# A change to a kernel

A Trainium2 kernel in raw Bass. Each change is traced through the code before it is run; then its result is given, and at the end why.

## The inputs

From the reference program:

~~~python
D_MODEL = 1024
BATCH = 1
SEQ = 128
DEPTH = 2
DEC_BATCH = 1
DEC_SEQ = 256
PAST_LEN = 128
GRID_W = 64
N_MOD = 6
EPS = 1e-6
POOL_WIDTH = 256
POOL_GROUPS = 4
POOL_GROUP_CH = POOL_WIDTH // POOL_GROUPS
POOL_WINDOWS = (2, 4, 8, 16)
SSD_WIDTH = 256
SSD_HEAD_DIM = 64
SSD_HEADS = SSD_WIDTH // SSD_HEAD_DIM
SSD_GROUPS = 2
SSD_STATE = 128
SSD_CONV = 5
SSD_CHUNK = 128
SSD_CONV_CH = SSD_WIDTH + 2 * SSD_GROUPS * SSD_STATE
ATT_HEADS = 4
ATT_HEAD_DIM = 64
ATT_QK = 2 * ATT_HEAD_DIM
ATT_V = 2 * ATT_HEAD_DIM
ATT_WIDTH = ATT_HEADS * ATT_V
Q_BLOCK = 128
ROPE_THETA = 10000.0
MIX_WIDTH = POOL_WIDTH + SSD_WIDTH + ATT_WIDTH
IN_COLS = POOL_WIDTH + SSD_WIDTH + SSD_CONV_CH + 2 * SSD_HEADS + 2 * ATT_HEADS * ATT_QK + ATT_HEADS * ATT_V
PEER_HEADS = 8
PEER_KEYS = 128
PEER_EXPERTS = PEER_KEYS * PEER_KEYS
PEER_TOPK = 16
PEER_QDIM = 256
PEER_HALF = PEER_QDIM // 2
PEER_BLOCK = 128
kernel_name = "hybrid_pool_ssd_diffattn_peer_dit_step"
~~~

The reference program's inputs, by name, type and shape:

~~~text
x_prompt: float32 [1, 128, 1024]
x_sample: float32 [1, 256, 1024]
cache_attn_k: float32 [1, 2, 128, 4, 128]
cache_attn_v: float32 [1, 2, 128, 4, 128]
state_ssd_fwd: float32 [1, 2, 4, 64, 128]
state_ssd_bwd: float32 [1, 2, 4, 64, 128]
c: float32 [1, 1024]
c_ctx: float32 [1024]
mod_w: float32 [2, 1024, 6144]
mod_b: float32 [2, 6144]
norm1_w: float32 [2, 1024]
norm2_w: float32 [2, 1024]
w_in: float32 [2, 1024, 2824]
pool_w: float32 [2, 4, 64, 64]
pool_scale: float32 [2, 256]
ssd_conv_w: float32 [2, 768, 5]
ssd_conv_b: float32 [2, 768]
ssd_A_log: float32 [2, 2, 4]
ssd_dt_bias: float32 [2, 2, 4]
ssd_D: float32 [2, 2, 4]
ssd_norm_w: float32 [2, 256]
attn_lambda: float32 [2, 4, 64]
attn_subln_w: float32 [2, 128]
w_out: float32 [2, 1024, 1024]
peer_wq: float32 [2, 1024, 2048]
peer_keys: float32 [2, 2, 8, 128, 128]
peer_u: float32 [2, 16384, 1024]
peer_v: float32 [2, 16384, 1024]
final_norm_w: float32 [1024]
~~~

## The kernel

This version passes the check below. Parts that the changes do not touch are left out, as marked.

~~~python
from contextlib import ExitStack
import numpy as np
import concourse.bass as bass
from concourse import mybir
ALU = mybir.AluOpType
ACT = mybir.ActivationFunctionType
F32 = mybir.dt.float32
U32 = mybir.dt.uint32
AX_X = mybir.AxisListType.X
P = 128
D = 1024
DB = D // P
DEPTH = 2
EPS = 1e-6
POOL_WINDOWS = (2, 4, 8, 16)
GRID_W = 64
SSD_HEADS = 4
CONV_BLOCKS = 6
TAPS = 5
ATT_HEADS = 4
ATT_SCALE = 64 ** -0.5
PEER_HEADS = 8
TOPK = 16
EXPERTS = 128 * 128
PICKS = PEER_HEADS * TOPK
CHUNK = 512
BANKS = 4
RING = 10
UNIT = 4
LOT = 64
SHARE = 16
QUAD = 32
LAG = 19
GAP = 3
CELLS = ((0, 1, 16), (1, 1, 8), (2, 2, 5), (4, 4, 3), (8, 8, 1))
PACKED = sum(rows * columns for _, rows, columns in CELLS)
NEG = -1e30
RANK = 1024.0
LOWEST = -3.0e38
STEPS = 2 * DEPTH
W_SLOTS = 2
W_PLACES = 5
MOD_ROWS = 62
MOD_SUMS = {"first": [(0, j) for j in (2, 3, 0, 1)], "second": [(0, j) for j in (4, 5, 8, 9, 6, 7)],
            "next": [(1, j) for j in (2, 3, 0, 1, 4, 5, 8, 9, 6, 7, 10, 11)], "last": [(0, 10), (0, 11)]}
MOD_SUM_OF = {which: name for name, members in MOD_SUMS.items() for which in members}
MOD_SCALES = {"first": (0,), "second": (1,), "next": (0, 1), "last": ()}
MOD_AT = {"cum": [(0, 4), (0, 5)], "summed": [(0, 8), (0, 9)], "states": [(0, 6)], "scanned": [(0, 7), (1, 2)],
          ("head", 0): [(1, 3)], ("head", 1): [(1, 0)], ("head", 2): [(1, 1)], "mid": [(1, 4), (1, 5), (1, 8)],
          ("choose", 0): [(1, 9)], ("choose", 1): [(1, 6)], ("choose", 2): [(1, 7)]}
MOD_BESIDE = {"cum": [(1, 10)], "summed": [(1, 11), (0, 10)], "states": [(0, 11)]}
def mod_at(*points):
    return [which for point in points for which in MOD_AT[point]]
MOD_EARLY = mod_at("cum", "summed", "states", "scanned", ("head", 0), ("head", 1), ("head", 2))
MOD_LATE = mod_at(*(("choose", i) for i in range(3)))
MOD_LAST = [which for point in ("cum", "summed", "states") for which in MOD_BESIDE[point]]
PARTS = ((0, 4), (4, 8))
W_IN = {"pz": (0, 512), "xb0": (512, 512), "xb1": (1024, 264), "q": (1288, 512), "k": (1800, 512), "v": (2312, 512)}
def shape_constants():
    j, i = np.arange(P)[:, None], np.arange(P)[None, :]
    parts = {
# ... lines 62 to 65 left out
        "iota": np.tile(RANK * np.arange(TOPK, dtype=np.float32), (P, 1)),
# ... lines 67 to 72 left out
    col = (n % GRID_W).astype(np.float32)[:, None] * inv.astype(np.float32)
# ... lines 74 to 78 left out
    parts["lam"] = np.tile(np.array([lam_init + [1.0 - x for x in lam_init]]), (P, 1))
    at, where = 0, {}
# ... lines 81 to 94 left out
    def __init__(self, sems, known):
        self.sems, self.known, self.reached, self.total = sems, known, {}, {}
    def mark(self, name, *key, n=1):
        self.total[name] = self.total.get(name, 0) + n
        self.reached[name, *key] = self.total[name]
        return self.sems[name], n
    def after(self, name, *key):
        if not self.known:
            return self.sems[name], 1
        return self.sems[name], self.known[name, *key]
EVENTS = """indexed consts_in x_in cond_in cond_ready par_in par_ready bias_in
norms_in mod_used mod_copied mod_whole cache_in init_in band_in keys_in newk newv states_out fw_in y_out
ss h1 rope conv_sum conv dt_abs dt_exp dt_sum dt_ln dta nacs decays rep E M xw enter yo_done silu_z y_n
par_lam lam mx aw o_n h2 x_mid topk_diff topk_exp picked act_done gelu vw acc_free x_new y_ready
pool_step act_step v_step sums o_done h_kept""".split()
def build_pass(nc, io, where, known):
    jobs, events = known or ({}, {})
    stack = ExitStack()
    with stack:
        def sb(name, cols, dt=F32, rows=P):
            return stack.enter_context(nc.sbuf_tensor(name, [rows, cols], dt))
        sems = {n: stack.enter_context(nc.semaphore(n)) for n in EVENTS}
        for n in range(BANKS):
            sems["psum_full", n] = stack.enter_context(nc.semaphore(f"psum_full{n}"))
            sems["psum_taken", n] = stack.enter_context(nc.semaphore(f"psum_taken{n}"))
        w_landed = [stack.enter_context(nc.semaphore(f"w_landed{n}")) for n in range(W_PLACES)]
        row_landed = [stack.enter_context(nc.semaphore(f"row_landed{n}")) for n in range(RING + W_SLOTS * DB * CHUNK // D + 33)]
        u_used = stack.enter_context(nc.semaphore("u_used"))
        v_used = stack.enter_context(nc.semaphore("v_used"))
        M = Marks(sems, events)
        mark, after = M.mark, M.after
# ... lines 126 to 129 left out
        mod_a, mod_b, mod_g1 = sb("mod_a", D), sb("mod_b", D), sb("mod_g1", D)
        mod_g2 = sb("mod_g2", D)
        wring = [sb(f"wring{n}", DB * CHUNK) for n in range(W_SLOTS)]
        ring = sb("ring", RING * D)
        rows = [ring[:, n * D:(n + 1) * D] for n in range(RING)]
        vw = [sb(f"vw{n}", SHARE * QUAD) for n in range(2)]
        work = sb("work", 18220)
        mod_rows = sb("mod_rows", CHUNK)
        mod_norm = [sb(f"mod_norm{n}", CHUNK) for n in range(2)]
        n_const = sum(n for _, n in where.values())
        const = sb("const", n_const)
        par = sb("par", 520)
        small = sb("small", 92)
# ... lines 143 to 147 left out
        psum = [stack.enter_context(nc.psum_tensor(f"psum{n}", [P, CHUNK], F32)) for n in range(BANKS)]
        acc = [stack.enter_context(nc.psum_tensor(f"acc{n}", [P, CHUNK], F32)) for n in range(2)]
        h_kept = stack.enter_context(nc.psum_tensor("h_kept", [P, D], F32))
        def c(name, a=0, n=None):
            at, size = where[name]
            return const[:, at + a:at + (size if n is None else a + n)]
        ident, ones = c("ident"), c("ones")
        tri = [c("tri", 0, P), c("tri", P, P)]
        mask = [c("mask", 0, P), c("mask", P, P)]
        def region(at, n):
            return work[:, at:at + n]
        class Layout:
            pass
        def blocks_of(at, b, n):
            return region(at, b * n).rearrange("p (b n) -> p b n", b=b)
        def latent_layout():
            L = Layout()
# ... lines 165 to 198 left out
        def context_layout(early):
            L = Layout()
# ... lines 201 to 232 left out
        rstd = small[:, 20:24]
# ... lines 234 to 239 left out
        columns = par[:, 30:41]
# ... lines 241 to 247 left out
        dta = par[:, 472:488]
        dt_end = par[:, 488:504]
        dt_tmp = par[:, 504:520]
        cond = sb("cond", DB * MOD_ROWS)
        cond3 = cond[:, :].rearrange("p (b m) -> p b m", b=DB)
        dt_u = par[:, 200:248]
        root, root_bits = sb("root", 8), sb("root_bits", 4, U32)
        def of_layer(layer):
            return slice(QUAD * layer, QUAD * layer + 24)
        def dots_at(k, t):
            return (sum(st.T for st in steps[:k]) + t) % 2 * PICKS
        vw_places = [held[:, :] for held in vw] + [region(16384 + i * CHUNK, CHUNK) for i in range(2)]
        def vw_of(k, t, q):
            return vw_places[q % (4 if k == STEPS - 1 else 2)]
        def job(pe, *key):
            n = len(numbers)
            numbers[key] = n
            if n >= BANKS:
                pe.wait_ge(sems["psum_taken", n % BANKS], n // BANKS)
            return psum[n % BANKS]
        def number(key):
            return jobs.get(key, 0)
        def bank(*key):
            return psum[number(key) % BANKS]
        def made(*key):
            n = numbers.get(key, number(key))
            return sems["psum_full", n % BANKS], 1
        def full(*key):
            return sems["psum_full", number(key) % BANKS], number(key) // BANKS + 1
        def take(*key):
            took.append(key)
            return sems["psum_taken", number(key) % BANKS], 1
        def taken(*key):
            return sems["psum_taken", number(key) % BANKS], number(key) // BANKS + 1
        class Step:
            def __init__(self, k):
                self.k, self.layer, self.s = k, k // 2, 1 - k % 2
                self.first = k % 2 == 0
                self.lat = self.s == 0
                self.T = 2 - self.s
                self.X = 2 * self.s
                self.N = P * self.T
                self.NK = self.N + (P if self.lat else 0)
                self.early = k == 1
                self.ahead = k == 3
                self.L = layouts[k]
        steps = [Step(k) for k in range(STEPS)]
        chunks = []
        for st in steps:
# ... lines 297 to 327 left out
        def chunk_used(n):
            key = chunks[n][1]
            return after("mod_used", *key[1:]) if key[0] == "mod" else full(*key)
        def chunk_line(*key):
            return w_places[w_place[chunk_no[key]]][:, 0:DB * W_IN.get(key[0], (0, CHUNK))[1]]
        def chunk(*key):
            return chunk_line(*key).rearrange("p (b n) -> p b n", b=DB)
        def chunk_landed(*key):
            n = chunk_no[key]
            return w_landed[w_place[n]], 16 * w_filled[n]
# ... lines 338 to 349 left out
        def spare(views, first, last):
            extra.append((range(len(slots), len(slots) + len(views)), first, last))
            slots.extend(views)
# ... lines 353 to 376 left out
        def norm_at(st, which):
            return 2 if st.early and which == 0 else 0
        def row(*key):
            n = row_no[key]
            return slots[slot_of[n]], row_landed[slot_of[n]], 16 * filled[n]
        block = stack.enter_context(nc.Block())
        @block.sync
        def _(sp):
            def load(dst, src, name, *key):
                sp.dma_start(dst, src).then_inc(*mark(name, *key, n=16))
            def load_chunk(*key):
                n = chunk_no[key]
                if w_before[n] is not None:
                    sp.wait_ge(*chunk_used(w_before[n]))
                kind = key[0]
                if kind == "mod":
                    src, at, width = io["mod_w"][key[1]], key[2] * CHUNK, CHUNK
                elif kind in ("wo", "wq"):
                    src, at, width = io["w_out" if kind == "wo" else "peer_wq"][key[1] // 2], key[2] * CHUNK, CHUNK
                else:
                    src, (at, width) = io["w_in"][key[1] // 2], W_IN[kind]
                sp.dma_start(chunk_line(*key), src[:, DB * at:DB * (at + width)]).then_inc(w_landed[w_place[n]], 16)
            def load_params(layer):
                if layer:
                    last = steps[2 * layer - 1]
                    sp.wait_ge(*taken("pm", last.k, 1))
                    sp.wait_ge(*taken("oT", last.k, last.T - 1))
                load(par[:, 0:456], io["params"][layer], "par_in", layer)
            def modulation(members):
                for which in members:
                    load_chunk("mod", *which)
            load(cond[:, :], io["cond"], "cond_in")
            load(const[:, :], io["const"], "consts_in")
            load(mod_rows[0:56, :], io["mod_bias"], "bias_in")
            modulation(MOD_SUMS["first"][:2])
            for n in range(2):
                load(mod_norm[n][0:56, :], io["mod_norms"][n], "norms_in")
            load(x[2][:, :], io["x_prompt"][0], "x_in", 2)
            for st in steps:
                k, layer = st.k, st.layer
                if st.first:
                    if k == 0:
                        modulation(MOD_SUMS["first"][2:])
                    load_chunk("q", k)
# ... lines 421 to 441 left out
                if st.lat:
# ... lines 443 to 448 left out
                    load(st.L.enter0, io["states"][layer], "init_in", layer)
                    sp.wait_ge(*full("pz", k, st.T - 1))
                    load(st.L.band, io["band_lat"], "band_in", k)
                    if k == 1:
# ... lines 453 to 464 left out
                if not st.lat:
                    sp.wait_ge(*taken("st", k))
                    for d, name in enumerate(("new_f", "new_b")):
                        sp.dma_start(io[name][0, layer].rearrange("(g h) p n -> (h p) g n", g=2),
                                     st.L.enter0[:, d * 256:(d + 1) * 256].rearrange("p (g n) -> p g n", g=2))\
                          .then_inc(*mark("states_out", layer, n=16))
                sp.wait_ge(*full("o", k, st.T - 1, ATT_HEADS - 1))
                load(st.L.keysT, io["peer_keys"][layer], "keys_in", k)
                for cc in range(4):
# ... lines 474 to 480 left out
            for st in steps[-2:]:
                if st.lat:
                    sp.wait_ge(*after("h2", st.k, st.T - 1))
                else:
                    sp.wait_ge(*after("act_done", st.k, 0, PICKS // LOT - 1))
# ... lines 486 to 496 left out
        def _(pool):
            for n, (kind, k, t, r) in enumerate(stream):
                col = (steps[k].X + t) * PICKS
                if kind == "u" and r == 0:
                    pool.wait_ge(*after("indexed", k, t, 0))
                if kind == "u" and k == 0 and r == PARTS[1][0] * TOPK:
                    pool.wait_ge(*after("indexed", k, t, 1))
                if kind == "v" and r == 0:
                    pool.wait_ge(*after("picked", k, t))
# ... lines 506 to 519 left out
        def _(pe):
            mm, tr = nc.tensor.matmul, nc.tensor.transpose
            def modulation(members):
                for layer, j in members:
                    whole = MOD_SUMS[MOD_SUM_OF[layer, j]]
                    pe.wait_ge(*chunk_landed("mod", layer, j))
                    w = chunk("mod", layer, j)
                    for b in range(DB):
                        g = b % 4 * QUAD
                        ins = mm(acc[layer][g:g + QUAD, :], cond3[:, b, 30 - 2 * j:62 - 2 * j], w[:, b, :],
                                 start=((layer, j) == whole[0] and b < 4), stop=((layer, j) == whole[-1] and b >= 4))
                    ins.then_inc(*mark("mod_used", layer, j))
            def modulation_beside(st, point):
                if st.k == 1:
                    modulation(MOD_BESIDE[point])
            def add_groups(name):
                layer = MOD_SUMS[name][0][0]
                p = job(pe, "modr", name)
                pe.wait_ge(*after("mod_copied", name))
                mm(p[QUAD * layer:QUAD * (layer + 1), :], c("quad"), mod_part[name], start=True, stop=True)\
                    .then_inc(*made("modr", name))
            def modulation_first():
                pe.wait_ge(*after("consts_in"))
                pe.wait_ge(*after("cond_ready"))
                modulation(MOD_SUMS["first"])
                add_groups("first")
            def widen(st, vec, name):
                for half in range(2):
                    p = job(pe, name, st.k, vec, half)
                    at = QUAD * st.layer + 2 * (2 * vec + half) + st.s
                    mm(p[:, :], ident[of_layer(st.layer), at:at + 1].broadcast_to([24, P]), mod_rows[of_layer(st.layer), :],
                       start=True, stop=True).then_inc(*made(name, st.k, vec, half))
            def widen_first(st):
                pe.wait_ge(*after("mod_whole", "next" if st.layer else "first"))
                widen(st, 1, "mod_a")
                widen(st, 0, "mod_b")
            def widen_second(st):
                pe.wait_ge(*after("mod_whole", "next" if st.layer else "second"))
                widen(st, 2, "mod_g1")
                widen(st, 4, "mod_a")
                widen(st, 3, "mod_b")
            def modulate_at(st, point):
                if st.k == 0:
                    modulation(MOD_AT.get(point, ()))
                    if point == ("head", 1):
                        add_groups("second")
            def turn_h(st, which, only=None):
                name = ("hT1", "hT2")[which]
                for t in range(st.T) if only is None else (only,):
                    pe.wait_ge(*after(("h1", "h2")[which], st.k, t))
                    for half in range(2):
                        p = job(pe, name, st.k, t, half)
                        for i in range(4):
                            b = 4 * half + i
                            ins = tr(p[:, i * P:(i + 1) * P], hn[st.X + t][:, b * P:(b + 1) * P], ident)
                        ins.then_inc(*made(name, st.k, t, half))
            def project(st, name, n, slot=0, key=None, only=None):
                k = st.k
                key = key or (name, k)
                pe.wait_ge(*chunk_landed(*key))
                w = chunk(*key)
                for t in range(st.T) if only is None else (only,):
                    jk = (name, k, t)
                    p = job(pe, *jk)
                    for b in range(DB):
                        ins = mm(p[:, 0:n], st.L.hT[0][:, b, t * P:(t + 1) * P], w[:, b, slot:slot + n],
                                 start=(b == 0), stop=(b == DB - 1))
                    ins.then_inc(*made(*jk))
            def conv_project(st, blocks, key):
                pe.wait_ge(*chunk_landed(*key))
                w = chunk(*key)
                for i, bb in enumerate(blocks):
                    p = job(pe, "xb", st.k, bb)
                    for b in range(DB):
                        ins = mm(p[:, 0:st.N], w[:, b, i * P:(i + 1) * P], st.L.hT[0][:, b, 0:st.N],
                                 start=(b == 0), stop=(b == DB - 1))
                    ins.then_inc(*made("xb", st.k, bb))
            def tile_ahead(st):
                widen_first(st)
                turn_h(st, 0, 0)
                pe.wait_ge(*taken("hT1", st.k, 0, 1))
                project(st, "q", CHUNK, only=0)
                project(st, "k", CHUNK, only=0)
            def opening(st):
                k, T = st.k, st.T
                behind = 1 if st.ahead else None
                yield "start"
                if not st.ahead:
                    widen_first(st)
                yield "h"
                turn_h(st, 0, behind)
                pe.wait_ge(*taken("hT1", k, T - 1, 1))
                project(st, "q", CHUNK, only=behind)
                yield ("in", 0)
                project(st, "k", CHUNK, only=behind)
                yield ("in", 1)
            def dense(st):
# ... lines 617 to 632 left out
                for t in range(T):
# ... lines 634 to 636 left out
                    ins = mm(p[:, o + 8:o + 16], ones, dta[:, 8 * t:8 * t + 8], start=True, stop=True)
                ins.then_inc(*made("cum", k))
                for t in range(T):
                    if st.lat:
# ... lines 641 to 643 left out
                    for side in range(2):
                        p = job(pe, "qkT", k, t, side)
                        for h in range(4):
                            at = side * 512 + h * P
                            ins = tr(p[:, h * P:(h + 1) * P], st.L.qk[t][:, at:at + P], ident)
                        ins.then_inc(*made("qkT", k, t, side))
                yield "conv"
                pe.wait_ge(*after("band_in", k))
                pe.wait_ge(*taken("pz", k, T - 1))
                for pair in range(2):
                    p = job(pe, "pl", k, pair)
                    for r in range(2):
                        g = 2 * pair + r
                        for ti in range(T):
                            ins = mm(p[64 * r:64 * r + 64, 0:N], st.L.pz[ti][:, g * 64:(g + 1) * 64],
                                     st.L.band[:, (g * T + ti) * N:(g * T + ti + 1) * N], start=(ti == 0), stop=(ti == T - 1))
                    ins.then_inc(*made("pl", k, pair))
                for pair in range(2):
                    p = job(pe, "pm", k, pair)
                    pe.wait_ge(*taken("pl", k, pair))
                    for r in range(2):
                        ins = mm(p[64 * r:64 * r + 64, 0:N], pool_w[64 * r:64 * r + 64, pair, :],
                                 st.L.pooledT[64 * r:64 * r + 64, pair, 0:N], start=True, stop=True)
                    ins.then_inc(*made("pm", k, pair))
                modulate_at(st, "summed")
                modulation_beside(st, "summed")
                pe.wait_ge(*after("conv", k))
                for t in range(T):
                    p = job(pe, "xbn", k, t)
                    for b in range(4):
                        ins = tr(p[:, b * P:(b + 1) * P], st.L.conv[:, b, t * P:(t + 1) * P], ident)
                    ins.then_inc(*made("xbn", k, t))
                p = job(pe, "st", k)
                for d in range(2):
# ... lines 678 to 733 left out
                def scores_of(t, h):
                    for m in range(2):
                        p = job(pe, "s", k, t, h, m)
                        mm(p[:, 0:st.NK], st.L.qT[64 * m:64 * m + 64, h, t * P:(t + 1) * P], st.L.kT[64 * m:64 * m + 64, h, 0:st.NK],
                           start=True, stop=True).then_inc(*made("s", k, t, h, m))
                def turn_o(t):
                    p = job(pe, "oT", k, t)
                    pe.wait_ge(*after("o_n", k, t))
                    for b in range(4):
                        ins = tr(p[:, b * P:(b + 1) * P], st.L.o_nat[t][:, b * P:(b + 1) * P], ident)
                    ins.then_inc(*made("oT", k, t))
# ... lines 745 to 785 left out
                def key_scores(t, i):
                    p = job(pe, "ps", k, t, i)
                    for j in range(4):
                        b = 4 * i + j
                        key = (b % 2) * PEER_HEADS + b // 2
                        ins = mm(p[:, j * P:(j + 1) * P], st.L.pqT[:, b, t * P:(t + 1) * P], st.L.keysT[:, key * P:(key + 1) * P],
                                 start=True, stop=True)
                    ins.then_inc(*made("ps", k, t, i))
                for b in range(16):
                    p = job(pe, "pq", k, b)
                    if b % 4 == 0:
                        pe.wait_ge(*chunk_landed("wq", k, b // 4))
                    for kb in range(DB):
                        ins = mm(p[:, 0:N], chunk("wq", k, b // 4)[:, kb, (b % 4) * P:(b % 4 + 1) * P], st.L.hT[1][:, kb, 0:N],
                                 start=(kb == 0), stop=(kb == DB - 1))
                    ins.then_inc(*made("pq", k, b))
                    if k == 0 and b == 7:
                        pe.wait_ge(*taken("pq", k, 7))
# ... lines 804 to 843 left out
        def _(act):
            A = nc.scalar.activation
            def copy_sum(name):
                members = MOD_SUMS[name]
                if name != "first":
                    act.wait_ge(*full("modr", list(MOD_SUMS)[list(MOD_SUMS).index(name) - 1]))
                act.wait_ge(*after("mod_used", *members[-1]))
                A(mod_part[name], acc[members[0][0]][:, :], ACT.Copy).then_inc(*mark("mod_copied", name))
            def widen(st, vec, name, dst):
                for half in range(2):
                    act.wait_ge(*full(name, st.k, vec, half))
                    ins = A(dst[:, half * CHUNK:(half + 1) * CHUNK], bank(name, st.k, vec, half)[:, :], ACT.Copy)
                    ins.then_inc(*take(name, st.k, vec, half))
            def widen_first(st):
                if st.k:
                    act.wait_ge(*after("h2", st.k - 1, steps[st.k - 1].T - 1))
                widen(st, 1, "mod_a", mod_a)
                widen(st, 0, "mod_b", mod_b)
            def widen_second(st):
                if st.k:
                    act.wait_ge(*after("x_mid", st.k - 1, steps[st.k - 1].T - 1))
                widen(st, 2, "mod_g1", mod_g1)
                act.wait_ge(*after("h1", st.k, st.T - 1))
                widen(st, 4, "mod_a", mod_a)
                widen(st, 3, "mod_b", mod_b)
            def modulation_first():
                copy_sum("first")
            def carry(dst, src, *key, scale=1.0):
                act.wait_ge(*full(*key))
                A(dst, src, ACT.Copy, scale=scale).then_inc(*take(*key))
            def square(st, which, only=None):
                for t in range(st.T) if only is None else (only,):
                    if which == 0:
                        if st.k == 0:
                            act.wait_ge(*after("x_in", 2))
                        elif st.k == 1:
                            act.wait_ge(*after("x_in", 1))
                        else:
                            act.wait_ge(*after("x_new", st.k - 2, t))
                    else:
                        act.wait_ge(*after("x_mid", st.k, t))
                    col = t + norm_at(st, which)
                    A(hn[st.X + t][:, :], x[st.X + t][:, :], ACT.Square, accum_out=ss[:, col:col + 1])\
                        .then_inc(*mark("ss", st.k, which, t))
            def turn_h(st, which, only=None):
                name = ("hT1", "hT2")[which]
                for t in range(st.T) if only is None else (only,):
                    for half in range(2):
                        carry(st.L.hT[which][:, 4 * half:4 * half + 4, t * P:(t + 1) * P],
                              bank(name, st.k, t, half)[:, :].rearrange("p (b n) -> p b n", b=4), name, st.k, t, half)
            def tile_ahead(st):
                square(st, 0, 0)
                widen_first(st)
                turn_h(st, 0, 0)
                act.wait_ge(*after("newv", st.layer))
                for name, where_to in (("q", 0), ("k", 512)):
                    carry(st.L.qk[0][:, where_to:where_to + 512], bank(name, st.k, 0)[:, :], name, st.k, 0)
            def opening(st):
                k, T = st.k, st.T
                square(st, 0, 1 if st.ahead else None)
                yield "start"
                if not st.ahead:
                    widen_first(st)
                yield "h"
                turn_h(st, 0, 1 if st.ahead else None)
                if k and st.lat:
                    act.wait_ge(*after("newv", st.layer))
                for name, where_to in (("q", 0), ("k", 512)):
                    for t in (1,) if st.ahead else range(T):
                        carry(st.L.qk[t][:, where_to:where_to + 512], bank(name, k, t)[:, :], name, k, t)
                    yield ("in", where_to // 512)
            def dense(st):
# ... lines 916 to 928 left out
                if st.first:
                    act.wait_ge(*after("par_in", st.layer))
                    A(a_log, a_log, ACT.Exp).then_inc(*mark("par_ready", st.layer))
                    act.wait_ge(*after("par_lam", st.layer))
                    A(dot2[:, 0:2], dot2[:, 0:2], ACT.Exp).then_inc(*mark("lam", st.layer))
                act.wait_ge(*after("dt_abs", k))
                A(dt_u[:, 0:8 * T], dt_u[:, 0:8 * T], ACT.Exp, scale=-1.0).then_inc(*mark("dt_exp", k))
                act.wait_ge(*after("dt_sum", k))
                A(dt_u[:, 32:32 + 8 * T], dt_u[:, 16:16 + 8 * T], ACT.Ln).then_inc(*mark("dt_ln", k))
# ... lines 938 to 963 left out
                for t in range(T):
# ... lines 965 to 967 left out
                    for d in range(2):
                        act.wait_ge(*full("seg", k, t, d))
                        if d == 0 and t:
                            act.wait_ge(*after("M", k, t - 1))
# ... lines 972 to 985 left out
                def exps(i):
                    t, h = heads[i]
                    act.wait_ge(*after("mx", k, t, h))
                    for m in range(2):
                        A(st.L.prob[i % 2][m][:, 0:st.NK], bank("s", k, t, h, m)[:, 0:st.NK], ACT.Exp,
                          bias=mx[i % 2][:, m:m + 1], scale=ATT_SCALE,
                          accum_out=sums[i % 2][:, m:m + 1]).then_inc(*take("s", k, t, h, m))
                def turn_o(t):
                    act.wait_ge(*full("oT", k, t))
                    A(st.L.catT[:, 4:8, t * P:(t + 1) * P], bank("oT", k, t)[:, :].rearrange("p (b n) -> p b n", b=4),
                      ACT.Copy, scale=subln_s).then_inc(*take("oT", k, t))
# ... lines 997 to 1036 left out
            def gather(kind, k, t, i):
                if kind == "s" and t == 0 and i == PICKS // SHARE - 1:
                    if k:
                        act.wait_ge(*after("x_new", k - 1, steps[k - 1].T - 1))
                    widen(steps[k], 5, "mod_g2", mod_g2)
                if kind != "g":
                    return
                at = dots_at(k, t) + i * LOT
                act.wait_ge(*after("act_done", k, t, i))
                A(dots[:, at:at + LOT], dots[:, at:at + LOT], ACT.Gelu_apprx_tanh).then_inc(*mark("gelu", k, t, i))
            act.wait_ge(*after("cond_in"))
            A(cond[:, :], cond[:, :], ACT.Silu).then_inc(*mark("cond_ready"))
            run_beside(steps, plans, modulation_first, opening, tile_ahead, dense, gather)
        @block.vector
        def _(dve):
            V = nc.vector
            done = [0]
            def d(ins):
                done[0] += 1
                ins.then_inc(sems["v_step"], 1)
            def settle():
                dve.wait_ge(sems["v_step"], done[0])
            def inverse_rms(out, sq, n):
                w = out.shape[1]
                mean, by = root[:, 0:w], root[:, 4:4 + w]
                d(V.tensor_scalar(mean, sq, 1.0 / n, EPS, ALU.mult, ALU.add))
                settle()
                d(V.tensor_single_scalar(root_bits[:, 0:w], mean.bitcast(U32), 1, ALU.logical_shift_right))
                settle()
                d(V.tensor_scalar(out.bitcast(U32), root_bits[:, 0:w], -1.0, float(0x5F3759DF), ALU.mult, ALU.add))
                settle()
                scale = 1.0
                for _ in range(3):
                    if w == 1:
                        d(V.scalar_tensor_tensor(by, out, mean, out, ALU.mult, ALU.mult))
                    else:
                        d(V.tensor_tensor(by, out, out, ALU.mult))
                        settle()
                        d(V.tensor_tensor(by, by, mean, ALU.mult))
                    settle()
                    d(V.scalar_tensor_tensor(out, by, 3.0 * scale * scale, out, ALU.subtract, ALU.mult))
                    settle()
                    scale *= -2.0 * scale * scale
                d(V.tensor_scalar(out, out, 1.0 / scale, None, ALU.mult))
                settle()
            def add_rows(name):
                layer = MOD_SUMS[name][0][0]
                lane = of_layer(layer)
                dve.wait_ge(*full("modr", name))
                V.tensor_tensor(mod_rows[lane, :], mod_rows[lane, :], bank("modr", name)[lane, :], ALU.add)\
                    .then_inc(*take("modr", name))
                dve.wait_ge(*taken("modr", name))
                for n in MOD_SCALES[name]:
                    ins = V.scalar_tensor_tensor(mod_rows[lane, :], mod_rows[lane, :], c("scales", n, 1)[lane, :],
                                                 mod_norm[n][lane, :], ALU.add, ALU.mult)
                    if n == MOD_SCALES[name][-1]:
                        ins.then_inc(*mark("mod_whole", name))
                        dve.wait_ge(*after("mod_whole", name))
                    else:
                        d(ins)
                        settle()
            def modulation_first():
                dve.wait_ge(*after("bias_in"))
                dve.wait_ge(*after("norms_in"))
                add_rows("first")
            def modulate(st, which, only=None):
                name = ("h1", "h2")[which]
                for t in range(st.T) if only is None else (only,):
                    dve.wait_ge(*after("ss", st.k, which, t))
                    col = t + norm_at(st, which)
                    inverse_rms(rstd[:, col:col + 1], ss[:, col:col + 1], D)
                    h = hn[st.X + t][:, :]
                    dve.wait_ge(*taken("mod_a", st.k, 4 if which else 1, 1))
                    d(V.scalar_tensor_tensor(h, x[st.X + t][:, :], rstd[:, col:col + 1], mod_a[:, :], ALU.mult, ALU.mult))
                    settle()
                    dve.wait_ge(*taken("mod_b", st.k, 3 if which else 0, 1))
                    V.tensor_tensor(h, h, mod_b[:, :], ALU.add).then_inc(*mark(name, st.k, t))
            def rounds(values, which, width, top, index, t, at):
                for r in range(2):
                    for b in which:
                        d(V.max(top[:, b * TOPK + 8 * r:b * TOPK + 8 * r + 8], values[:, b * width:(b + 1) * width]))
                    settle()
                    for b in which:
                        d(V.max_index(index[:, b * TOPK + 8 * r:b * TOPK + 8 * r + 8],
                                      top[:, b * TOPK + 8 * r:b * TOPK + 8 * r + 8], values[:, b * width:(b + 1) * width]))
                    settle()
                    if r == 0:
                        for b in which:
                            d(V.match_replace(values[:, b * width:(b + 1) * width], top[:, b * TOPK:b * TOPK + 8],
                                              values[:, b * width:(b + 1) * width], LOWEST))
                        settle()
                    yield ("choose", t, at + r)
            def regroup(make, to, at, n):
                for j in range(4):
                    for m in range(4):
                        make(to[QUAD * m:QUAD * (m + 1), at + j:at + n:4], j, m)
            def choose(st, t, part=None):
# ... lines 1134 to 1205 left out
                V.tensor_tensor(idx[:, at + picks.start:at + picks.stop], half_f[0], half_f[1], ALU.add)\
                    .then_inc(*mark("indexed", k, t, part or 0))
                dve.wait_ge(*after("indexed", k, t, part or 0))
                if part == 0:
                    return
# ... lines 1211 to 1226 left out
                dve.wait_ge(*after("picked", k, t))
                yield ("exp", t)
            def tile_ahead(st):
                modulate(st, 0, 0)
            def opening(st):
                yield "start"
                modulate(st, 0, 1 if st.ahead else None)
                yield "h"
                yield ("in", 0)
                yield ("in", 1)
            def dense(st):
                k, T, N = st.k, st.T, st.N
                yield ("in", 2)
# ... lines 1240 to 1258 left out
                if st.first:
                    dve.wait_ge(*after("par_in", st.layer))
                    pr = lam_in.rearrange("p (a b) -> p a b", a=4)
                    d(V.tensor_tensor_reduce(pr[:, 0, :], pr[:, 0, :], pr[:, 1, :], 1.0, 0.0, ALU.mult, ALU.add, dot2[:, 0:1]))
# ... lines 1263 to 1267 left out
                if st.first:
                    dve.wait_ge(*after("par_ready", st.layer))
                    d(V.tensor_scalar(a_log, a_log, -1.0, None, ALU.mult))
                    dve.wait_ge(*after("lam", st.layer))
# ... lines 1272 to 1350 left out
                    V.tensor_tensor(st.L.enter1, st.L.enter1, bank("st", k)[:, :], ALU.add).then_inc(*take("st", k))
# ... lines 1352 to 1405 left out
                def row_max(i):
                    t, h = heads[i]
                    for m in range(2):
                        dve.wait_ge(*full("s", k, t, h, m))
                        d(V.reduce_max(mx[i % 2][:, m:m + 1], bank("s", k, t, h, m)[:, 0:st.NK], AX_X))
                    settle()
                    V.tensor_scalar(mx[i % 2], mx[i % 2], -ATT_SCALE, None, ALU.mult).then_inc(*mark("mx", k, t, h))
                def weights_of(i):
                    t, h = heads[i]
                    for m in range(2):
                        dve.wait_ge(*taken("s", k, t, h, m))
                    sm = sums[i % 2]
                    d(V.reciprocal(sm, sm))
                    settle()
                    d(V.tensor_scalar(sm[:, 1:2], sm[:, 1:2], lam, None, ALU.mult))
                    p0, p1 = (st.L.prob[i % 2][m][:, 0:st.NK] for m in range(2))
                    d(V.tensor_scalar(p0, p0, sm[:, 0:1], None, ALU.mult))
                    settle()
                    V.scalar_tensor_tensor(p0, p1, sm[:, 1:2], p0, ALU.mult, ALU.add).then_inc(*mark("aw", k, t, h))
# ... lines 1425 to 1545 left out
def previous_tile(steps, k, t):
    if t:
        return k, t - 1
    return k - 1, steps[k - 1].T - 1
def pauses_of(st):
    T = st.T
# ... lines 1552 to 1570 left out
BESIDE_CHOICE = {("choose", 0, 0): "u0", ("choose", 0, 1): "u1", ("choose", 0, 2): "u2", ("choose", 0, 3): "u3",
                 ("choose", 0, 4): "u4", ("choose", 0, 6): "u5", ("choose", 0, 7): "u6"}
BESIDE_EARLY = {
    ("in", 2): "u7 u8", ("in", 3): "u9 u10", ("in", 4): "u11 u12", "dt": "u13",
    "conv": "u14", ("decay", 0): "u15", ("seg", 0): "g0 u16 u17", ("decay", 1): "w0 s0 s1 u18", ("seg", 1): "u19"}
BESIDE_LATENT = {
# ... lines 1577 to 1586 left out
BESIDE_OPENING = {"h": "u0 u1", ("in", 0): "u2 u3 u4", ("in", 1): "u5", ("in", 2): "u6 u7", ("in", 3): "u8 u9", ("in", 4): "u10"}
def beside_latent(st, early):
    texts = BESIDE_LATENT | BESIDE_EARLY if early else BESIDE_LATENT | BESIDE_OPENING | {"dt": "u11"}
    return {name: [(word[0], st.k, 0, int(word[1:])) for word in text.split()] for name, text in texts.items()}
def events_two(st):
    per, lots = PICKS // UNIT, LOT // UNIT
    at = {}
    def put(slot, rank, *event):
        at.setdefault(slot, []).append((rank, event))
    for t in range(st.T):
        first = t * per
        behind = first + LAG + t * GAP
# ... lines 1599 to 1608 left out
ROOM = 0.8
EARLY = 8
def spread(plan, names, events):
    whole, so_far, done = sum(w for _, w in names), 0.0, 0
    for name, weight in names:
        so_far += weight
        upto = int(len(events) * so_far / whole + 1e-6)
        plan.setdefault(name, [])
        plan[name] = plan[name] + events[done:upto]
        done = max(done, upto)
# ... lines 1619 to 1624 left out
        def part(first, last):
            return names[labels.index(first):labels.index(last) + 1]
# ... lines 1627 to 1645 left out
BEFORE = {("mid", 0): ("start",), ("wq", 0): ("h",), ("ps", 0): (("in", 0), ("in", 1))}
# ... lines 1647 to 1649 left out
        ahead = opening(following) if following and following.early else None
# ... lines 1651 to 1661 left out
        def beside(name):
            for event in plan.get(name, []):
                gather(*event)
# ... lines 1665 to 1673 left out
PLAIN = ["x_prompt", "x_sample", "cache_attn_v", "peer_u", "peer_v", "final_norm_w"]
def by_chunks(w, widths):
    at, parts = 0, []
    for width in widths:
        part = w[:, :, at:at + width].reshape(DEPTH, DB, P, width)
        parts.append(part.transpose(0, 2, 1, 3).reshape(DEPTH, P, DB * width))
        at += width
    return np.concatenate(parts, 2)
# ... lines 1682 to 1688 left out
    for layer in range(DEPTH):
# ... lines 1690 to 1704 left out
    def columns(at, a, n):
        params[:, :, at:at + n] = a.reshape(DEPTH, n, P).transpose(0, 2, 1)
    def same(at, a, n):
        params[:, :, at:at + n] = a.reshape(DEPTH, 1, n)
# ... lines 1709 to 1720 left out
OUTPUTS = {"y_prompt": (1, 128, 1024), "y_sample": (1, 256, 1024), "new_k": (1, DEPTH, 128, 4, 128),
           "new_v": (1, DEPTH, 128, 4, 128), "new_f": (1, DEPTH, 4, 64, 128), "new_b": (1, DEPTH, 4, 64, 128)}
def declare(nc, arrays):
    io = {name: nc.dram_tensor(name + "_in", a.shape, F32, kind="ExternalInput").ap() for name, a in arrays.items()}
    for name, shape in OUTPUTS.items():
        io[name] = nc.dram_tensor(name + "_out", shape, F32, kind="ExternalOutput").ap()
    for name in ("peer_u", "peer_v"):
        io[name] = io[name].rearrange("l e d -> (l e) d")
    return io
def kernel(**inputs):
    import concourse.bacc as bacc
    from concourse.bass_utils import run_bass_kernel_spmd
    where, const, band_lat, band_ctx = shape_constants()
    arrays = laid_out({name: np.asarray(a) for name, a in inputs.items()})
    arrays |= {"const": const, "band_lat": band_lat, "band_ctx": band_ctx}
    known = None
    for _ in range(2):
        nc = bacc.Bacc("TRN2", target_bir_lowering=False, num_devices=1)
        known = build_pass(nc, declare(nc, arrays), where, known)
    r = run_bass_kernel_spmd(nc, [{name + "_in": a for name, a in arrays.items()}], core_ids=[0]).results[0]
    return tuple(r[name + "_out"] for name in OUTPUTS)
~~~

## The check

Each version is built for the chip and then run in the instruction-level simulator with its race detector on. The run must end, and the outputs must be finite and agree with the reference within bounds. A version can fail by a data race, a semaphore race, a deadlock, NaN or inf, wrong values, a read of memory that it has not written, or a refusal by the build. The simulator fills memory that was never written with NaN and refuses most reads of bytes that still belong to an earlier tile.

## Change 1, to the kernel above

~~~diff
--- before.py
+++ after.py
@@ -102,7 +102,7 @@
         if not self.known:
             return self.sems[name], 1
         return self.sems[name], self.known[name, *key]
-EVENTS = """indexed consts_in x_in cond_in cond_ready par_in par_ready bias_in
+EVENTS = """indexed consts_in x_prompt_in x_in cond_in cond_ready par_in par_ready bias_in
 norms_in mod_used mod_copied mod_whole cache_in init_in band_in keys_in newk newv states_out fw_in y_out
 ss h1 rope conv_sum conv dt_abs dt_exp dt_sum dt_ln dta nacs decays rep E M xw enter yo_done silu_z y_n
 par_lam lam mx aw o_n h2 x_mid topk_diff topk_exp picked act_done gelu vw acc_free x_new y_ready
@@ -133,7 +133,7 @@
         ring = sb("ring", RING * D)
         rows = [ring[:, n * D:(n + 1) * D] for n in range(RING)]
         vw = [sb(f"vw{n}", SHARE * QUAD) for n in range(2)]
-        work = sb("work", 18220)
+        work = sb("work", 18200)
         mod_rows = sb("mod_rows", CHUNK)
         mod_norm = [sb(f"mod_norm{n}", CHUNK) for n in range(2)]
         n_const = sum(n for _, n in where.values())
@@ -251,9 +251,13 @@
         cond = sb("cond", DB * MOD_ROWS)
         cond3 = cond[:, :].rearrange("p (b m) -> p b m", b=DB)
         dt_u = par[:, 200:248]
+        columns_of = sb("columns_of", 32)
         root, root_bits = sb("root", 8), sb("root_bits", 4, U32)
         def of_layer(layer):
             return slice(QUAD * layer, QUAD * layer + 24)
+        def mod_column(st, vec, b):
+            at = b % 4 * 8 + 2 * (2 * vec + b // 4) + st.s
+            return columns_of[:, at:at + 1]
         def dots_at(k, t):
             return (sum(st.T for st in steps[:k]) + t) % 2 * PICKS
         vw_places = [held[:, :] for held in vw] + [region(16384 + i * CHUNK, CHUNK) for i in range(2)]
@@ -411,7 +415,7 @@
             modulation(MOD_SUMS["first"][:2])
             for n in range(2):
                 load(mod_norm[n][0:56, :], io["mod_norms"][n], "norms_in")
-            load(x[2][:, :], io["x_prompt"][0], "x_in", 2)
+            load(x[2][:, :], io["x_prompt"][0], "x_prompt_in")
             for st in steps:
                 k, layer = st.k, st.layer
                 if st.first:
@@ -542,6 +546,7 @@
                 pe.wait_ge(*after("consts_in"))
                 pe.wait_ge(*after("cond_ready"))
                 modulation(MOD_SUMS["first"])
+                turn_h(steps[0], 0)
                 add_groups("first")
             def widen(st, vec, name):
                 for half in range(2):
@@ -549,10 +554,13 @@
                     at = QUAD * st.layer + 2 * (2 * vec + half) + st.s
                     mm(p[:, :], ident[of_layer(st.layer), at:at + 1].broadcast_to([24, P]), mod_rows[of_layer(st.layer), :],
                        start=True, stop=True).then_inc(*made(name, st.k, vec, half))
-            def widen_first(st):
+            def turn_rows(st):
+                lane = slice(QUAD * st.layer, QUAD * st.layer + 8)
                 pe.wait_ge(*after("mod_whole", "next" if st.layer else "first"))
-                widen(st, 1, "mod_a")
-                widen(st, 0, "mod_b")
+                p = job(pe, "columns", st.layer)
+                for i in range(4):
+                    ins = tr(p[:, i * 8:(i + 1) * 8], mod_rows[lane, i * P:(i + 1) * P], ident[lane, lane])
+                ins.then_inc(*made("columns", st.layer))
             def widen_second(st):
                 pe.wait_ge(*after("mod_whole", "next" if st.layer else "second"))
                 widen(st, 2, "mod_g1")
@@ -595,7 +603,6 @@
                                  start=(b == 0), stop=(b == DB - 1))
                     ins.then_inc(*made("xb", st.k, bb))
             def tile_ahead(st):
-                widen_first(st)
                 turn_h(st, 0, 0)
                 pe.wait_ge(*taken("hT1", st.k, 0, 1))
                 project(st, "q", CHUNK, only=0)
@@ -604,10 +611,11 @@
                 k, T = st.k, st.T
                 behind = 1 if st.ahead else None
                 yield "start"
-                if not st.ahead:
-                    widen_first(st)
+                if st.first:
+                    turn_rows(st)
                 yield "h"
-                turn_h(st, 0, behind)
+                if k:
+                    turn_h(st, 0, behind)
                 pe.wait_ge(*taken("hT1", k, T - 1, 1))
                 project(st, "q", CHUNK, only=behind)
                 yield ("in", 0)
@@ -854,11 +862,6 @@
                     act.wait_ge(*full(name, st.k, vec, half))
                     ins = A(dst[:, half * CHUNK:(half + 1) * CHUNK], bank(name, st.k, vec, half)[:, :], ACT.Copy)
                     ins.then_inc(*take(name, st.k, vec, half))
-            def widen_first(st):
-                if st.k:
-                    act.wait_ge(*after("h2", st.k - 1, steps[st.k - 1].T - 1))
-                widen(st, 1, "mod_a", mod_a)
-                widen(st, 0, "mod_b", mod_b)
             def widen_second(st):
                 if st.k:
                     act.wait_ge(*after("x_mid", st.k - 1, steps[st.k - 1].T - 1))
@@ -867,6 +870,7 @@
                 widen(st, 4, "mod_a", mod_a)
                 widen(st, 3, "mod_b", mod_b)
             def modulation_first():
+                square(steps[0], 0)
                 copy_sum("first")
             def carry(dst, src, *key, scale=1.0):
                 act.wait_ge(*full(*key))
@@ -875,7 +879,7 @@
                 for t in range(st.T) if only is None else (only,):
                     if which == 0:
                         if st.k == 0:
-                            act.wait_ge(*after("x_in", 2))
+                            act.wait_ge(*after("x_prompt_in"))
                         elif st.k == 1:
                             act.wait_ge(*after("x_in", 1))
                         else:
@@ -887,23 +891,32 @@
                         .then_inc(*mark("ss", st.k, which, t))
             def turn_h(st, which, only=None):
                 name = ("hT1", "hT2")[which]
+                if which == 0:
+                    act.wait_ge(*taken("columns", st.layer))
                 for t in range(st.T) if only is None else (only,):
                     for half in range(2):
+                        if which == 0:
+                            act.wait_ge(*full(name, st.k, t, half))
+                            for b in range(4 * half, 4 * half + 4):
+                                ins = A(st.L.hT[0][:, b, t * P:(t + 1) * P], bank(name, st.k, t, half)[:, b % 4 * P:(b % 4 + 1) * P],
+                                        ACT.Identity, scale=mod_column(st, 1, b), bias=mod_column(st, 0, b))
+                            ins.then_inc(*take(name, st.k, t, half))
+                            continue
                         carry(st.L.hT[which][:, 4 * half:4 * half + 4, t * P:(t + 1) * P],
                               bank(name, st.k, t, half)[:, :].rearrange("p (b n) -> p b n", b=4), name, st.k, t, half)
             def tile_ahead(st):
                 square(st, 0, 0)
-                widen_first(st)
                 turn_h(st, 0, 0)
                 act.wait_ge(*after("newv", st.layer))
                 for name, where_to in (("q", 0), ("k", 512)):
                     carry(st.L.qk[0][:, where_to:where_to + 512], bank(name, st.k, 0)[:, :], name, st.k, 0)
             def opening(st):
                 k, T = st.k, st.T
-                square(st, 0, 1 if st.ahead else None)
+                if k:
+                    square(st, 0, 1 if st.ahead else None)
                 yield "start"
-                if not st.ahead:
-                    widen_first(st)
+                if st.first:
+                    carry(columns_of[:, :], bank("columns", st.layer)[:, 0:32], "columns", st.layer)
                 yield "h"
                 turn_h(st, 0, 1 if st.ahead else None)
                 if k and st.lat:
@@ -1096,6 +1109,7 @@
                         d(ins)
                         settle()
             def modulation_first():
+                modulate(steps[0], 0)
                 dve.wait_ge(*after("bias_in"))
                 dve.wait_ge(*after("norms_in"))
                 add_rows("first")
@@ -1106,10 +1120,13 @@
                     col = t + norm_at(st, which)
                     inverse_rms(rstd[:, col:col + 1], ss[:, col:col + 1], D)
                     h = hn[st.X + t][:, :]
-                    dve.wait_ge(*taken("mod_a", st.k, 4 if which else 1, 1))
+                    if which == 0:
+                        V.tensor_scalar(h, x[st.X + t][:, :], rstd[:, col:col + 1], None, ALU.mult).then_inc(*mark(name, st.k, t))
+                        continue
+                    dve.wait_ge(*taken("mod_a", st.k, 4, 1))
                     d(V.scalar_tensor_tensor(h, x[st.X + t][:, :], rstd[:, col:col + 1], mod_a[:, :], ALU.mult, ALU.mult))
                     settle()
-                    dve.wait_ge(*taken("mod_b", st.k, 3 if which else 0, 1))
+                    dve.wait_ge(*taken("mod_b", st.k, 3, 1))
                     V.tensor_tensor(h, h, mod_b[:, :], ALU.add).then_inc(*mark(name, st.k, t))
             def rounds(values, which, width, top, index, t, at):
                 for r in range(2):
@@ -1230,7 +1247,8 @@
                 modulate(st, 0, 0)
             def opening(st):
                 yield "start"
-                modulate(st, 0, 1 if st.ahead else None)
+                if st.k:
+                    modulate(st, 0, 1 if st.ahead else None)
                 yield "h"
                 yield ("in", 0)
                 yield ("in", 1)
~~~

### Trace

1. Hunks in order.
 - EVENTS gains `x_prompt_in`.
 - `work` goes from 18220 to 18200 columns.
 - `columns_of` [128, 32] and `mod_column` are new.
 - The x[2] load marks `x_prompt_in`.
 - PE `modulation_first` calls `turn_h(steps[0], 0)` before `add_groups`.
 - PE `widen_first` becomes `turn_rows`, one job `("columns", layer)` with four transposes. `tile_ahead` and `opening` are adapted.
 - ACT loses `widen_first` with its `h2` wait. `square(steps[0], 0)` moves forward, `turn_h` for which == 0 applies scale and bias from `columns_of`, and `opening` carries the columns.
 - DVE `modulate` for which == 0 becomes one `tensor_scalar`, and step 0's call moves into `modulation_first`.

2. Index check of the columns. `mod_rows` row `QUAD*layer + 2*(2*vec+half) + s` holds 512 channels. vec 0 uses rows 0..3 and vec 1 rows 4..7, so 8 rows suffice. Transpose i writes p[:, 8i:8i+8] with column r = channel i*128+p of row r. `mod_column` uses `b % 4 * 8 + 2*(2*vec + b//4) + s`. For k=0 (s=1), vec 1, b=6: 16 + 2*3 + 1 = 23, that is i=2, row 7, half 1. Channel 512+256+p equals block 6. For b=0, vec 0, s=0 the column is 0. The last, b=7, vec 1, s=1, is 24+7 = 31, inside 32.

3. Legality of the transposes. For layer 1 the lane is 32:40. `mod_rows[lane, i*P:(i+1)*P]` is [8,128], and `ident[lane, lane]` is an 8x8 identity on the same partitions. The output is [128, 8] fp32 in one bank, 32 columns used. Start partition 32 is a valid row tile. Each element is written once, so clearing written-bits between the four loses nothing.

4. Values. Old: h = x*rstd*mod_a + mod_b, then transpose. New: transpose(x*rstd), then `ACT.Identity` with scale column vec 1 and bias column vec 0. The Trainium skill's ScalarE page gives `func(scale * in + bias)` with per-partition pointer operands, and after the transpose the partition is the channel. Input PSUM, output SBUF, operands [128,1] SBUF are accepted. The algebra matches.

5. Are rows 0..7 complete when read? PE waits `mod_whole "first"`. The "first" members are j = 2, 3, 0, 1, covering rows 0..7 of layer 0, and MOD_SCALES for "first" is (0,). Later `add_rows("second")` rewrites lane 0:24, but it waits `full("modr","second")`, a matmul PE issues after the transposes. The matmul page says matmuls complete in order, so the read is protected. Layer 1 waits "next", whose scales are (0, 1).

6. Start-up by hand. PE: modulation of four chunks in `acc`; then job 0 (bank 0) and job 1 (bank 1) for hT1; job 2 (bank 2) modr; job 3 (bank 3) columns; then `wait taken("hT1",0,0,1)` = bank 1 value 1; q is job 4 (bank 0, needs taken 1). ACT: Silu; square after `x_prompt_in` 16; copy_sum waits `mod_used`; carry of columns waits bank 3 full 1; turn_h takes banks 0 and 1. DVE: waits ss, makes h1, then bias and norms, then add_rows on bank 2. PE's wait for h1 depends on the x load. SP issues it after two chunks and the norms, and none of these needs a PE result beyond `mod_used`, which PE produces before turn_h. Is there a cycle? None: h1 needs only SP, ACT square and DVE.

7. Semaphore counts. Bank 3's taken count is 1 after the columns carry. `act.wait_ge(*taken("columns", ...))` in turn_h for k=0 waits on that same carry, which orders the ACT write of `columns_of` before its use as scale and bias. At k=1 the same threshold has long been passed. At k=2 the key is ("columns", 1), carried in opening(2); the ahead step k=3 shares that layer. Each bank's takes stay serial, since `job` waits for the previous taken.

8. The rename. `x_in` loses 16 from its total. Marks are recomputed, so `after("x_in", 1)` follows. The printed reader of key 2 is `square`, which is changed. A further reader in omitted lines cannot be tested here.

9. Removed waits. ACT once waited `h2(k-1)` before overwriting mod_a. Now the first write of mod_a in step k is vec 4 in `widen_second`, after `wait h1(k, T-1)`. Does h1(k) follow h2(k-1) on DVE? In the old version h1(k) needed `taken("mod_a", k, 1, 1)`, which ACT gave only after h2(k-1), and DVE makes both marks. Had DVE issued h1(k) earlier, the passing version would have deadlocked. Hence h1(k) comes later, for k=1 and the ahead k=3 too. The PSUM page calls the VectorE queue strict FIFO, and mod_a's read in h2 is settled before the h2 mark. For mod_b, whose reader carries the h2 mark, PE `turn_h` waits h2 and ACT then waits full("hT2"), provided that ACT turn_h precedes the next `widen_second`, as the dense order requires.

10. Writes into `hT[0]` by ACT still depend on full("hT1"), thus on h1(k), thus on a DVE position after h2(k-1). The removed wait therefore takes no ordering away from aliased regions either. The transitive form of step 9 covers tile_ahead(3).

11. In ACT turn_h four activations share one `then_inc`. Blocks 0..3 are read from one bank, and PE may refill it once taken. The ScalarE queue is FIFO, and the passing `widen` was already consumed through half 1 alone, with half 0 counted on another bank. The last increment covers the earlier three. Neighbouring activations write disjoint hT blocks.

12. DVE's new `tensor_scalar` reads rstd after `inverse_rms`, which ends in `settle()`. It writes hn over ACT's Square output after the `ss` wait. Nothing on DVE reads h next. `modulate` needs no constants, so preceding `bias_in` is harmless. For k=0, opening skips square, PE turn_h and modulate, so no mark is duplicated. ACT turn_h still runs in opening(0) and consumes jobs 0 and 1.

13. Overwriting `columns_of` at k=2 follows ACT's k=1 turn_h in queue order, with many completed waits between them.

14. Space: +32 - 20 = 12 columns, 48 bytes. The total cannot be formed, since buffers are left out. Whether a layout reaches past column 18200 lies in `latent_layout` and `context_layout`, left out. The printed use, `16384 + 2*512` = 17408, fits.

15. Weighing: no printed line leaves a hazard. The riskiest new access is ACT's reading of `columns_of` as scale and bias across steps, closed by `act.wait_ge(*taken("columns", st.layer))`. The residual risk is the shrunken `work` and a hidden `x_in` key 2 reader. The forecast is a pass.

Verdict before the run: it passes the check (chance of passing: 83 in 100).

### Result

The version passed the check. It also gave the right result on a Trainium2 chip.

## Why change 1 passed

A near version failed with a semaphore race:

~~~text
SemaphoreRace: SP (I-67) increments semaphore 102:x_in from 16 to 32 and is not ordered after Activation (I-11302)'s wait for it >= 16, which can be met by SP (I-59) (incremented it to 16) and also by this update: on hardware the wait may pass after either.
~~~

From that version to this one:

~~~diff
--- before.py
+++ after.py
@@ -103,5 +103,5 @@
             return self.sems[name], 1
         return self.sems[name], self.known[name, *key]
-EVENTS = """indexed consts_in x_in cond_in cond_ready par_in par_ready bias_in
+EVENTS = """indexed consts_in x_prompt_in x_in cond_in cond_ready par_in par_ready bias_in
 norms_in mod_used mod_copied mod_whole cache_in init_in band_in keys_in newk newv states_out fw_in y_out
 ss h1 rope conv_sum conv dt_abs dt_exp dt_sum dt_ln dta nacs decays rep E M xw enter yo_done silu_z y_n
@@ -416,5 +416,5 @@
             for n in range(2):
                 load(mod_norm[n][0:56, :], io["mod_norms"][n], "norms_in")
-            load(x[2][:, :], io["x_prompt"][0], "x_in", 2)
+            load(x[2][:, :], io["x_prompt"][0], "x_prompt_in")
             for st in steps:
                 k, layer = st.k, st.layer
@@ -880,5 +880,5 @@
                     if which == 0:
                         if st.k == 0:
-                            act.wait_ge(*after("x_in", 2))
+                            act.wait_ge(*after("x_prompt_in"))
                         elif st.k == 1:
                             act.wait_ge(*after("x_in", 1))
~~~

The easiest thing to break was the wait for the prompt tile. `square(steps[0], 0)` now runs first in the ScalarE `modulation_first`, so that wait moved to a new place. In the near version it was `after("x_in", 2)`, a threshold of 16, on a semaphore that another load also raises.

The message gives the pair: SP I-67 raises `x_in` from 16 to 32, and nothing orders that after Activation I-11302's wait for >= 16, which I-59 was meant to meet. The deciding rule is the one behind the message: here the wait must not be satisfiable by a later update that is ordered neither after it nor after the increments that it counts.

Here `load(x[2][:, :], io["x_prompt"][0], "x_prompt_in")` is the only printed increment of its semaphore, and `act.wait_ge(*after("x_prompt_in"))` needs 16. Only that load can meet it. The DMA page gives the chip's reason: completions of two transfers in flight on one semaphore can fill each other's count.

The original kernel had the same shared `x_in` and passed. Why the pair was not reported there is not shown, since the order in `run_beside` and the later `x_in` load are left out. Moving the wait earlier in ScalarE's queue cannot by itself remove an order of I-67 after it.

The trace in hindsight. The forecast was right. Steps 6, 7 and 9 decided it: no cycle at start-up, the `columns` carry before its use, and the removed `h2` wait covered through `h1`. Step 8 read the rename as bookkeeping and never asked which increments could meet the wait, although `square` had moved; the near run shows this was the live risk. Step 9's `mod_b` order and step 14's `work` bound rested on left-out lines. The pass settles for the simulator the doubts over `work` at 18200 and a hidden reader of `x_in` key 2; the chip run gave the right result.

To carry over. When a change moves a wait on an engine, list every increment of that semaphore and check whether each later one that could also meet the wait there is ordered after the wait or after the increments that the wait counts; if one is not, a semaphore of its own for the awaited DMA settles it.
